# A change to a kernel

A Trainium2 kernel in Tile. Each change is traced through the code before it is run; then its result is given, and at the end why.

## The inputs

From the reference program:

~~~python
D_MODEL = 1024
BATCH = 1
SEQ = 1024
DEPTH = 2
DEC_BATCH = 1
DEC_SEQ = 64
PAST_LEN = 512
CHUNK = 64
PLE_DIM = 256
EPS = 1e-6
NEG_INF = -1e30
Q_BLOCK = 128
MLA_HEADS = 8
MLA_NOPE = 64
MLA_ROPE = 32
MLA_V = 64
MLA_Q_RANK = 256
MLA_KV_RANK = 128
MLA_WIDTH = MLA_HEADS * MLA_V
ROPE_THETA = 10000.0
POOL_WINDOWS = (2, 4, 8, 16)
POOL_GROUP_DIM = 64
POOL_WIDTH = 4 * POOL_GROUP_DIM
POOL_HIST = 15
CA_HEADS = 4
CA_HEAD_DIM = 64
CA_WIDTH = CA_HEADS * CA_HEAD_DIM
CA_LEFT_CHUNKS = 8
CA_WINDOW = CA_LEFT_CHUNKS * CHUNK
CA_MAX_REL = 128
N_BRANCH = 3
IN_SIZES = (MLA_Q_RANK, MLA_KV_RANK + MLA_ROPE, MLA_WIDTH, POOL_WIDTH, POOL_WIDTH, 3 * CA_WIDTH, CA_WIDTH, N_BRANCH * D_MODEL)
IN_TOTAL = MLA_Q_RANK + MLA_KV_RANK + MLA_ROPE + MLA_WIDTH + 2 * POOL_WIDTH + 4 * CA_WIDTH + N_BRANCH * D_MODEL
kernel_name = "hybrid_stream_mla_pool_chunkattn_step"
~~~

The reference program's inputs, by name, type and shape:

~~~text
x_prompt: float32 [1, 1024, 1024]
x_sample: float32 [1, 64, 1024]
cache_mla_ckv: float32 [2, 1, 512, 128]
cache_mla_krope: float32 [2, 1, 512, 32]
cache_ca_k: float32 [2, 1, 512, 4, 64]
cache_ca_v: float32 [2, 1, 512, 4, 64]
state_pool: float32 [2, 1, 15, 256]
p_prompt: float32 [2, 1, 1024, 256]
p_sample: float32 [2, 1, 64, 256]
norm_in: float32 [2, 1024]
w_in: float32 [2, 1024, 5536]
mla_q_norm: float32 [2, 256]
mla_w_uq: float32 [2, 256, 768]
mla_kv_norm: float32 [2, 128]
mla_w_ukv: float32 [2, 128, 1024]
mla_qn_nope: float32 [2, 64]
mla_qn_rope: float32 [2, 32]
mla_kn_nope: float32 [2, 64]
mla_kn_rope: float32 [2, 32]
w_o_mla: float32 [2, 512, 1024]
pool_w: float32 [2, 4, 64, 64]
pool_scale: float32 [2, 256]
w_o_pool: float32 [2, 256, 1024]
ca_qn: float32 [2, 64]
ca_kn: float32 [2, 64]
ca_rel_bias: float32 [2, 4, 257]
w_o_ca: float32 [2, 256, 1024]
w_out: float32 [2, 1024, 1024]
ple_norm: float32 [2, 1024]
w_ple_gate: float32 [2, 1024, 1024]
w_ple_proj: float32 [2, 256, 1024]
~~~

## The kernel

This version passes the check below. Parts that the changes do not touch are left out, as marked.

~~~python
from contextlib import ExitStack
import numpy as np
import concourse.bacc as bacc
import concourse.bass as bass
import concourse.tile as tile
from concourse import mybir
from concourse.bass_utils import run_bass_kernel_spmd
F32 = mybir.dt.float32
F32R = mybir.dt.float32r
BF16 = mybir.dt.bfloat16
AF = mybir.ActivationFunctionType
ALU = mybir.AluOpType
AX = mybir.AxisListType
PSUM = bass.MemoryType.PSUM
DRAM = bass.MemoryType.DRAM
L = 2
T = 1088
H = T // 2
C = H // 2
KT = 1600
EPS = 1e-6
NEG = -1e30
Z_HQ, Z_CKV, Z_KR, Z_QC, Z_KC, Z_VC, Z_UB = 0, 2, 3, 4, 6, 8, 10
Z_GA, Z_GB, Z_GC, Z_MIX = 12, 16, 18, 20
NZ = 44
W_ORDER = (0, 4, 1, 5, 2, 6, 3, 7, 8, 9) + tuple(range(10, 22))
# ... lines 27 to 32 stand in the diff
    def __init__(self, src, out, begin=None, mid=None):
        self.src, self.out, self.begin, self.mid = src, out, begin, mid
class K:
    def __init__(self, nc, tc, d):
        self.nc, self.tc, self.d = nc, tc, d
        self.tasks = []
    @staticmethod
    def raw(ap):
        return ap.bitcast(F32) if ap.dtype == F32R else ap
# ... lines 42 to 48 stand in the diff
                return
            try:
# ... lines 51 to 56 stand in the diff
    def hi(self, out, src, e="a"):
        nc = self.nc
        if e == "a":
            nc.scalar.copy(out, src)
        elif e == "v":
            nc.vector.tensor_copy(out, src)
        else:
            nc.gpsimd.tensor_scalar(out, src, 1.0, 1.0, op0=ALU.mult, op1=ALU.mult)
    def lo(self, out, src, hi, e="v"):
        (self.nc.vector if e == "v" else self.nc.gpsimd).tensor_sub(out, src, hi)
    def split(self, src, hi, lo, eh="a", el="v"):
        self.hi(hi, src, eh)
        self.lo(lo, src, hi, el)
    def mm3(self, ps, wh, wl, xh, xl, first=True, last=True):
        mm = self.nc.tensor.matmul
        mm(ps, lhsT=wh, rhs=xh, start=first, stop=False)
        mm(ps, lhsT=wh, rhs=xl, start=False, stop=False)
        mm(ps, lhsT=wl, rhs=xh, start=False, stop=last)
    def pool(self, name, side="left", bufs=1, **kw):
        return self.tc.tile_pool(name=name, bufs=bufs, side=side, reuse_waits="tile", **kw)
    def setup(self, es):
        tc, nc, d = self.tc, self.nc, self.d
        c = es.enter_context(tc.tile_pool(name="const", bufs=1))
        dp = es.enter_context(tc.tile_pool(name="scratch", bufs=1, space=DRAM))
        self.pg = es.enter_context(tc.tile_pool(name="pg", bufs=2, space=PSUM))
        self.pn = es.enter_context(tc.tile_pool(name="pn", bufs=2, space=PSUM))
        self.po = es.enter_context(tc.tile_pool(name="po", bufs=2, space=PSUM))
        self.sw = c.tile([128, NS], F32, name="sw")
        self.ld(self.sw, d["sw"])
        self.gn, self.gh = [], []
        for l in range(L):
            g = c.tile([128, NG], F32, name=f"gn{l}")
            self.ld(g, d["gains"][l])
            gh = c.tile([128, NG], F32, name=f"gh{l}")
            nc.vector.tensor_scalar(gh, g, -0.5, None, op0=ALU.mult)
            nc.vector.tensor_scalar(gh[:, G_CQ:G_CQ + 1], g[:, G_CQ:G_CQ + 1], -0.0625, None, op0=ALU.mult)
            self.gn.append(g)
            self.gh.append(gh)
# ... lines 95 to 98 left out
        self.cp = es.enter_context(tc.tile_pool(name="chain", bufs=3))
# ... lines 100 to 115 left out
        self.cq_d = f("cq", [2, 2, 128, T], F32R)
        self.ck_d = f("ck", [2, 128, KT], F32R)
        self.kr_d = f("kr", [2, 32, KT], F32R)
        self.q_d = f("q", [8, 2, 96, T], F32R)
        self.k_d = f("k", [4, 2, 128, KT], F32R)
        self.qc_d = f("qc", [2, 2, 128, T], F32R)
        self.kc_d = f("kc", [2, 2, 128, KT], F32R)
        self.vc_d = f("vc", [128, 13, 4, 128], F32R)
# ... lines 124 to 128 left out
    def rstd(self, sqs, col, ng, dst, w=T):
        nc = self.nc
        nb = (w + 127) // 128
        n = nb * ng
        ps = self.pn.tile([128, 512], F32, tag="n", name="ms")
        for b in range(nb):
            c0 = min(b * 128, w - 128)
            for i, sq in enumerate(sqs):
                nc.tensor.matmul(ps[:, b * ng:(b + 1) * ng], lhsT=sq[:, c0:c0 + 128], rhs=self.sw[:, col:col + ng],
                                 start=i == 0, stop=i == len(sqs) - 1)
        yield
        ch = self.cp.tile([128, 3, 32], F32, tag="chain", name="chain")
        r0, a, r = (ch[:, i, :n] for i in range(3))
        nc.scalar.activation(r0, ps[:, :n], AF.Abs_reciprocal_sqrt, bias=self.eps)
        nc.vector.tensor_mul(a, r0, r0)
        nc.vector.scalar_tensor_tensor(a, ps[:, :n], EPS, a, op0=ALU.add, op1=ALU.mult)
        nc.vector.scalar_tensor_tensor(r, a, 3.0, r0, op0=ALU.subtract, op1=ALU.mult)
        yield
        pt = self.pn.tile([128, 512], F32, tag="n", name="rT")
        nc.tensor.transpose(pt[:n, :128], r, self.ident)
        rt = self.cp.tile([32, 128], F32, tag="rt", name="rt")
        nc.vector.tensor_copy(rt[:n], pt[:n, :128])
        rd = self.dp.tile([ng, w], F32, name=f"rd{self.nr}")
        self.nr += 1
        m = nb - 1
        self.ld(rd[:, :m * 128].rearrange("g (b c) -> b g c", c=128), rt[:m * ng])
        self.ld(rd[:, m * 128:], rt[m * ng:n, m * 128 - (w - 128):])
        for g in range(ng):
            p = 128 // ng
            self.ld(dst[g * p:(g + 1) * p], rd[g:g + 1].to_broadcast([p, w]))
        yield
    def bop_tiles(self, pool):
        self.bop = {n: tuple(pool.tile([128, 4, H], F32R, name=f"{n}{s}") for s in "hl") for n in BOPS}
    def operand(self, n, f, kbs, eh, el):
        nc = self.nc
        for i, kb in enumerate(kbs):
            b11, b12, b21, b22 = f[kb]
            src = {"B11": b11, "T1": b12, "T2": b22, "B21": b21, "B22": b22, "T3": b11, "T4": b21}[n]
# ... lines 167 to 172 left out
            h, lo = self.bop[n]
            self.split(src, h[:, kb], lo[:, kb], eh[i % len(eh)], el[i % len(el)])
# ... lines 175 to 186 left out
    def quarters(a, b):
        return a[:, :H], a[:, H:], b[:, :H], b[:, H:]
    def gemm_pools(self, es):
        self.wp = es.enter_context(self.pool("wp", self.G))
    def gemm(self, pairs):
        nc, wp = self.nc, self.wp
        raw, wop, tmp = {}, {}, {}
        N = len(pairs)
        LA = 2
        def load(p, kh):
            if p < N:
                r = wp.tile([128, 4, 256], F32, tag="wraw", name="wraw", bufs=self.nraw)
                self.ld(r, pairs[p].src(kh))
                raw[p, kh] = r
        def prep(i):
# ... lines 202 to 204 left out
            a11, a21 = raw[p, 0][:, :, :128], raw[p, 0][:, :, 128:]
            a12, a22 = raw[p, 1][:, :, :128], raw[p, 1][:, :, 128:]
# ... lines 207 to 211 left out
            if n == "S2":
                t("S1", "S1", a21, a22, nc.vector.tensor_add)
                src = t("S2", "S2", tmp["S1"], a11, nc.vector.tensor_sub)
            elif n == "S3":
                src = t("S3", "S3", a11, a21, nc.vector.tensor_sub)
            elif n == "S4":
                src = t("S4", "S3", a12, tmp["S2"], nc.vector.tensor_sub)
            elif n == "S1":
                src = tmp["S1"]
            else:
                src = {"A11": a11, "A12": a12, "A22": a22}[n]
            hl = wp.tile([128, 2, 4, 128], F32R, tag="wop", name="wop", bufs=3)
            self.split(src, hl[:, 0], hl[:, 1], "a", "g" if j in (2, 4, 5) else "v")
# ... lines 225 to 233 left out
        for p, pair in enumerate(pairs):
# ... lines 235 to 238 left out
            for j in range(7):
                hl = wop.pop(p * 7 + j)
                bh, bl = self.bop[BOPS[j]]
                ps = self.pg.tile([128, 2, 512], F32, tag="g", name="g")
# ... lines 243 to 275 left out
    def half(t, ti):
        return t[:, ti * H:(ti + 1) * H].rearrange("p (a c) -> p a c", a=2)
# ... lines 278 to 325 left out
    def w_pairs(self, l, begin):
        nc, d = self.nc, self.d
        gh, zd = self.gh[l], self.z_d[l]
# ... lines 329 to 337 left out
            return S["sp"].tile([128, T], dt, tag=tag, name=name)
        def store_hl(t, dsts, rows=slice(0, 128)):
            h, lo = tmp("hi", "zh", F32R), tmp("lo", "zl", F32R)
# ... lines 341 to 344 left out
        def norm(tiles, col, ng, gcol, dst):
            sqs = []
            for i, t in enumerate(tiles):
                sq = tmp("sq" if i == 0 else "r", "sq")
# ... lines 349 to 372 left out
        ptok, stok = slice(0, 1024), slice(1024, T)
        def keydst(dt, rows=slice(0, 128)):
            return [(dt[0][rows, :1024], dt[1][rows, :1024], ptok), (dt[0][rows, 1536:], dt[1][rows, 1536:], stok)]
        def values(j, t):
            for b0, nb in ((0, 4), (4, 4), (12, 1)):
                ps = self.pn.tile([128, 4, 128], F32, tag="n", name="vt")
                for b in range(nb):
                    c0 = 960 if b0 == 12 else (b0 + b) * 128
                    nc.tensor.transpose(ps[:, b], t[:, c0:c0 + 128], self.ident)
                yield
                h = tmp("hi", "vh", F32R)[:, :1024].rearrange("p (b h c) -> p b h c", b=4, h=2)
                p0 = 64 if b0 == 12 else 0
                if p0:
                    nc.gpsimd.memset(h[:64, :nb].bitcast(F32), 0.0)
                src = ps[p0:, :nb].rearrange("p b (h c) -> p b h c", h=2)
                self.split(src, h[p0:, :nb, :, :64], h[p0:, :nb, :, 64:])
                self.st(self.vc_d[l][:, b0:b0 + nb, 2 * j:2 * j + 2], h[:, :nb])
                yield
        def caches():
            for j in range(2):
                t = tmp("sq", "kcache")
                self.ld(t[:, :512], d["cak_c"][l, j])
                yield
                h, lo = tmp("hi", "zh", F32R), tmp("lo", "zl", F32R)
                self.split(t[:, :512], h[:, :512], lo[:, :512], "a", "g")
                self.st(self.kc_d[l][j, 0][:, 1024:1536], h[:, :512])
                self.st(self.kc_d[l][j, 1][:, 1024:1536], lo[:, :512])
                yield
            t = tmp("sq", "ckvcache")
# ... lines 402 to 404 left out
            h, lo = tmp("hi", "zh", F32R), tmp("lo", "zl", F32R)
            self.split(t[:, :512], h[:, :512], lo[:, :512], "a", "g")
            self.split(t[64:96, 512:1024], h[64:96, 512:1024], lo[64:96, 512:1024], "a", "g")
            for i, x in enumerate((h, lo)):
# ... lines 409 to 411 left out
            t = tmp("sq", "vcache")[:, :1024].rearrange("p (b h c) -> p b h c", b=4, h=4)
            self.ld(t, d["cav_c"][l])
            yield
            for i in range(2):
                h = tmp("hi", "vh", F32R)[:, :1024].rearrange("p (b h c) -> p b h c", b=2, h=4)
                self.split(t[:, 2 * i:2 * i + 2], h[..., :64], h[..., 64:], "a", "g")
                self.st(self.vc_d[l][:, 8 + 2 * i:10 + 2 * i], h)
                yield
        def done(k):
            a, b = z.pop(k), z.pop(k + 1)
            if k == Z_HQ:
                def dst(i, t):
                    store_hl(t, [(self.cq_d[l][0, i], self.cq_d[l][1, i], slice(0, T))])
                self.tasks.append(norm([a, b], S_256, 1, G_Q, dst))
            elif k == Z_CKV:
# ... lines 427 to 429 left out
                def dst2(i, t):
                    self.st(d["krope"][l], t[64:96])
                    store_hl(t, keydst(self.kr_d[l], slice(0, 32)), slice(64, 96))
                self.tasks.append(norm([a], S_128, 1, G_KV, dst1))
                self.tasks.append(norm([b], S_QH, 2, G_KR, dst2))
            elif k in (Z_QC, Z_KC):
                for j, t in enumerate((a, b)):
                    def dst(_, t, j=j):
# ... lines 438 to 440 left out
                        else:
                            store_hl(t, [(self.qc_d[l][j, 0], self.qc_d[l][j, 1], slice(0, T))])
                    self.tasks.append(norm([t], S_64, 2, G_CQ if k == Z_QC else G_CK, dst))
            else:
                for j, t in enumerate((a, b)):
                    if k == Z_VC:
                        self.st(d["cav"][l][j], t)
                        self.tasks.append(values(j, t))
                    else:
                        self.st(zd[k + j], t)
        def out(k, mi, ti, op, ps, sb):
            m = k + mi
            if m not in z:
                z[m] = S["sp"].tile([128, T], F32, tag="z", name="z", bufs=4)
            o = self.half(z[m], ti)
            nc.vector.tensor_tensor(o, sb, ps, op=op)
            nc.gpsimd.tensor_mul(o, o, self.half(self.r, ti))
# ... lines 458 to 463 left out
            if (mi, ti) == (0, 1):
                done(k)
        def pair(i, p):
            return Pair(lambda kh: d["win"][l, p, kh], lambda *a: out(2 * p, *a), start if i == 0 else None,
                        lambda j: self.fill(2))
        return [pair(i, p) for i, p in enumerate(W_ORDER)], lambda: S["es"].close()
    def finish(self, xo, x, m, ti, l, gcol):
        c = slice(ti * H, ti * H + H)
        self.st(xo[m][:, c], x[m][:, c])
        self.sumsq(x[m], (m, ti) in ((0, 0), (4, 1)), ti)
        self.late.append(lambda e="g": self.gain(x[m][:, c], l, gcol, m, e))
    def gains(self, j):
        while len(self.late) > (2 if j < 6 else 3):
# ... lines 477 to 480 left out
    def out_pairs(self, l):
# ... lines 482 to 489 left out
        def out(p, mi, ti, op, ps, sb):
            o = self.half(x[p + 4 * mi], ti)
# ... lines 492 to 494 left out
            self.finish(self.xa_d[l], x, p + 4 * mi, ti, l, G_PLE)
# ... lines 496 to 501 left out
    def ple_pairs(self, l):
# ... lines 503 to 506 left out
        def new(src):
            t = self.xp.tile([128, T], F32, tag="x", name="x", bufs=8)
            self.ld(t, src)
# ... lines 510 to 516 left out
        def out(p, mi, ti, op, ps, sb):
# ... lines 518 to 520 left out
            nc.vector.tensor_mul(t, t, self.half(self.r, ti))
            nc.scalar.activation(t, t, AF.Sigmoid)
            g, o = self.half(pp[m], ti), self.half(x[m], ti)
            nc.vector.tensor_mul(g, g, t)
            nc.gpsimd.tensor_add(o, o, g)
            if last:
                self.st(xo[m][:, ti * H:(ti + 1) * H], x[m][:, ti * H:(ti + 1) * H])
            else:
                self.finish(xo, x, m, ti, l + 1, G_IN)
# ... lines 530 to 549 left out
        return [Pair(lambda kh, p=p: d["wpg"][l, p, kh], lambda *a, p=p: out(p, *a), lambda p=p: begin(p),
                     mid if p == 3 else None) for p in range(4)], next_begin
    def attention(self, units, look=2):
        pv = []
        n = len(units)
        for i in range(n + look + 1):
            t = units[i - look] if look <= i < n + look else None
# ... lines 557 to 563 stand in the diff
                t.transposes(0)
            if i < n:
                units[i].exp()
            if t:
                t.transposes(4)
# ... lines 569 to 597 stand in the diff
        def norm():
            nc.vector.reciprocal(st[:, 3:4], st[:, 2:3])
            nc.gpsimd.tensor_scalar(u.p[:, :n], u.p[:, :n], st[:, 3:4], 1.0, op0=ALU.mult, op1=ALU.mult)
        u.norm = norm
    def unit(self, u, blocks, n, grp, qb, v, o, r0):
# ... lines 603 to 608 stand in the diff
            if samp:
                u.end()
        u.weigh = weigh
    def transp(self, p, bb, cols, grp, samp, half):
        if not bb:
            return
        nc = self.nc
        w = 64 if samp else 128
        o = 0 if samp else 128 * half
        ps = self.pn.tile([128, 4, 128], F32, tag="n", name="pT")
        for j, c0 in enumerate(cols):
            nc.tensor.transpose(ps[:, j], p[:, c0:c0 + 128], self.ident)
        for b in bb:
            if b // 4 not in grp:
                grp[b // 4] = self.sp.tile([128, 4, 2, 256], F32R, tag="PT", name="PT", bufs=4)
            grp.setdefault("have", {}).setdefault(b, set()).add(half)
        j = 0
        while j < len(bb):
            m = min(len(bb) - j, 4 - bb[j] % 4)
            t = grp[bb[j] // 4][:, bb[j] % 4:bb[j] % 4 + m]
            self.split(ps[:, j:j + m, 128 - w:], t[:, :, 0, o:o + w], t[:, :, 1, o:o + w], "a", "v")
            j += m
    def weigh(self, grp, v, o, r0, c0, w):
        nc = self.nc
        have = grp["have"]
        if w == 256:
            for b, hs in have.items():
                if len(hs) == 1:
                    z = 128 * (1 - next(iter(hs)))
                    nc.gpsimd.memset(grp[b // 4][:, b % 4, :, z:z + 128].bitcast(F32), 0.0)
        ps = self.po.tile([128, 512], F32, tag="o", name="pv")
        bl = sorted(have)
        for i, b in enumerate(bl):
            t = grp[b // 4]
# ... lines 643 to 647 left out
        nc.vector.tensor_add(o[r0:r0 + 64, c0:c0 + w], ps[:64, :w], t[:64, :w])
    def gated(self, l, o, gate, i):
        g = self.sp.tile([128, T], F32, tag="gate", name="gate", bufs=1)
# ... lines 651 to 654 left out
    def ca_units(self, l):
        nc, d, sp = self.nc, self.d, self.sp
        hd, ot, vt = {}, {}, {}
        def load(h):
            if h > 3:
                return self.mla_load(0)
            r, j = slice(64 * (h % 2), 64 * (h % 2) + 64), h // 2
# ... lines 662 to 678 stand in the diff
        def unit(h, qb, grp):
            u = Unit()
            samp = qb == 8
            blocks = list(range(8, 13)) if samp else list(range(max(0, qb - 4), qb + 1))
            n = 576 if samp else 128 * len(blocks)
            nb = 2 if n > 512 else 1
            w = n // nb
            k0 = 1024 if samp else 128 * blocks[0]
            q0 = 960 if samp else 128 * qb
            def o():
                if h // 2 not in ot:
                    ot[h // 2] = sp.tile([128, T], F32, tag="o", name="o", bufs=2)
                return ot[h // 2]
            def end():
                if h % 2:
# ... lines 694 to 700 stand in the diff
                        load(0)
                    load(h + 1)
                q, k1, k2, bp, bs = hd[h]
                ps = self.pg.tile([128, 2, 512], F32, tag="g", name="S")
                for kk in (k1, k2):
# ... lines 706 to 712 stand in the diff
                                               op0=ALU.add, scale=1.0, scalar=-3e38, op1=ALU.max, accum_out=st[:, 0:1])
                self.softmax(u, s[:, :n], n, 0, st, 1.0)
            u.scores = scores
            return u
        units = []
        for h in range(4):
            grp = None
            for qb in range(9):
                if qb % 2 == 0:
                    grp = {}
                units.append(unit(h, qb, grp))
        return units
    def mla_load(self, h):
        if h > 7:
            return
        l, sp = self.l, self.sp
        while self.ready["k"] <= h // 2 or self.ready["q"] <= h:
            self.fill()
        j, i = h // 2, h % 2
        t = []
        for n, (a, tag) in enumerate(((T, "Q0"), (T, "Q1"), (KT, "K0"), (KT, "K1"))):
            x = sp.tile([128, a], F32R, tag=tag, name=tag)
            if n < 2:
                self.ld(x[0:96], self.q_d[l][h, n])
            else:
# ... lines 738 to 767 stand in the diff
        scale = float(np.float32(96.0) ** np.float32(-0.5))
        self.l = l
        ot = {}
        class Unit:
            pass
        def unit(h, qb, grp):
            u = Unit()
            samp = qb == 8
            blocks = list(range(8, 13)) if samp else list(range(qb + 1))
            n = 576 if samp else 128 * len(blocks)
            nb = 2 if n > 512 else 1
            w = n // nb
            k0 = 1024 if samp else 0
            q0 = 960 if samp else 128 * qb
            def o():
                if h // 2 not in ot:
                    ot[h // 2] = sp.tile([128, T], F32, tag="o", name="o", bufs=2)
                return ot[h // 2]
            def end():
                if h % 2:
                    j = h // 2
# ... lines 789 to 798 stand in the diff
                ps = self.pg.tile([128, 2, 512], F32, tag="g", name="S")
                ww = max(w, 256)
                for i, (q, k) in enumerate(((qh, kh), (qh, kl), (ql, kh))):
                    for c in range(nb):
                        nc.tensor.matmul(ps[:, c, :ww], lhsT=q[0:96, q0:q0 + 128], rhs=k[0:96, k0 + c * w:k0 + c * w + ww],
                                         start=i == 0, stop=i == 2 and (samp or c < nb - 1))
                if not samp:
                    nc.tensor.matmul(ps[:, nb - 1, w - 64:w], lhsT=self.mq, rhs=self.mk, start=False, stop=True)
                st = sp.tile([128, 4], F32, tag="st", name="st", bufs=4)
                pv = ps[:, :nb, :w]
                nc.vector.tensor_reduce(st[:, 0:1], pv, axis=AX.XY, op=ALU.max)
                self.softmax(u, pv, n, nb, st, scale)
            u.scores = scores
            return u
        units = []
        for h in range(8):
            grp = None
            for qb in range(9):
                if qb % 2 == 0:
                    grp = {}
                units.append(unit(h, qb, grp))
# ... lines 820 to 825 stand in the diff
            s2 = es.enter_context(self.pool("s2e", self.B, 2))
            yield from self.ple_proj(l, s2)
        while self.ready["o"] < 2:
            yield
        with ExitStack() as es:
            s2 = es.enter_context(self.pool("s2b", self.B, 2))
            yield from self.merge_bc(l, s2)
    def keys(self, l, sp):
# ... lines 834 to 840 stand in the diff
            self.ld(ck[i], self.ck_d[l][i])
        yield
        pend = []
        def apply(j, t, r):
            nc.vector.tensor_mul(t, t, r)
            for c in (slice(0, 800), slice(800, KT)):
                h = sp.tile([128, 800], F32R, tag="h", name="kh", bufs=2)
                lo = sp.tile([128, 800], F32R, tag="h", name="kl", bufs=2)
                self.split(t[:, c], h, lo, "a", "g")
                self.ld(self.k_d[l][j, 0][:, c], h)
                self.ld(self.k_d[l][j, 1][:, c], lo)
                yield
# ... lines 853 to 869 stand in the diff
            yield from self.rstd([sq], S_64, 2, r, KT)
            pend = [apply(j, t, r)]
        for f in pend:
            yield from f
    def queries(self, l, sp):
        nc, d = self.nc, self.d
        cq = [sp.tile([128, 2, T], F32R, tag=f"cq{i}", name="cq", bufs=1) for i in range(2)]
        for i in range(2):
            for j in range(2):
                self.ld(cq[i][:, j], self.cq_d[l][i, j])
        gcs = sp.tile([128, T], F32, tag="gcs", name="gcs", bufs=1)
        self.ld(gcs, d["cs"])
        nc.vector.tensor_scalar(gcs, gcs, self.gh[l][:, G_QH:G_QH + 1], None, op0=ALU.mult)
        yield
        pend = []
        def apply(h, t, r):
            nc.gpsimd.tensor_mul(t, t, r)
            rot = sp.tile([128, T], F32, tag="sq", name="rot", bufs=2)
# ... lines 888 to 898 stand in the diff
            yield
        for h in range(8):
            wr = sp.tile([128, 2, 128], F32, tag="wr", name="wr")
# ... lines 902 to 922 stand in the diff
    def pool_branch(self, l, sp):
        nc, d = self.nc, self.d
        zd = self.z_d[l]
        W = 1120
        for j in range(2):
            u = sp.tile([128, W], F32, tag="pu", name="pu")
# ... lines 929 to 935 left out
            g = sp.tile([128, T], F32, tag="pg", name="pgate")
# ... lines 937 to 940 left out
            def dbl(dst, src, s, p0=0):
                nc.gpsimd.tensor_add(dst[p0:, s:], src[p0:, s:], src[p0:, :W - s])
                nc.scalar.copy(dst[p0:, :s], src[p0:, :s])
# ... lines 944 to 958 left out
            nc.vector.scalar_tensor_tensor(pl[:, :1024], b[:, 16:1040], sc, u[:, 16:1040], op0=ALU.mult, op1=ALU.subtract)
            nc.vector.scalar_tensor_tensor(pl[:, 1024:], b[:, 1056:], sc, u[:, 1056:], op0=ALU.mult, op1=ALU.subtract)
# ... lines 961 to 963 left out
            hi = sp.tile([128, T], F32R, tag="ph", name="ph")
            lo = sp.tile([128, T], F32R, tag="plo", name="plo")
            self.split(pl, hi, lo, "a", "g")
            wr = sp.tile([128, 128], F32, tag="pw", name="pw")
            self.ld(wr, d["poolw"][l, j])
            wh = sp.tile([128, 2, 128], F32R, tag="pwh", name="pwh")
            self.split(wr, wh[:, 0], wh[:, 1])
            yield
            yield
            o = sp.tile([128, T], F32, tag="po", name="po")
            for c0, c1 in CH3:
                ps = self.po.tile([128, 512], F32, tag="o", name="pbm")
                self.mm3(ps[:, :c1 - c0], wh[:, 0], wh[:, 1], hi[:, c0:c1], lo[:, c0:c1])
                nc.vector.scalar_tensor_tensor(o[:, c0:c1], ps[:, :c1 - c0], self.gn[l][:, G_PS + j:G_PS + j + 1],
                                               g[:, c0:c1], op0=ALU.mult, op1=ALU.mult)
                yield
            self.ld(self.mbo_d[l][j], o)
    def merge_bc(self, l, sp):
        nc, d = self.nc, self.d
        zd = self.z_d[l]
        for ti in range(2):
            tc_ = slice(ti * H, ti * H + H)
            hl = []
            for j in range(4):
                t = sp.tile([128, H], F32, tag="of", name="of")
                self.ld(t, (self.mbo_d[l][j] if j < 2 else self.o_d[l][j - 2])[:, tc_])
                h = sp.tile([128, H], F32R, tag=f"oh{j}", name="oh", bufs=1)
                lo = sp.tile([128, H], F32R, tag=f"ol{j}", name="ol", bufs=1)
                self.split(t, h, lo, "a", "g")
                hl.append((h, lo))
                yield
            for m in range(8):
                wr = sp.tile([128, 4, 128], F32, tag="wr", name="wr")
                self.ld(wr, d["wbc"][l, m])
                g1 = sp.tile([128, H], F32, tag="g1", name="g1")
                self.ld(g1, zd[Z_MIX + 8 + m][:, tc_])
                g2 = sp.tile([128, H], F32, tag="g2", name="g2")
                self.ld(g2, zd[Z_MIX + 16 + m][:, tc_])
                w = sp.tile([128, 2, 4, 128], F32R, tag="w", name="w")
                self.split(wr, w[:, 0], w[:, 1])
                yield
                for g, b in ((g1, 0), (g2, 2)):
                    for c in range(2):
                        cc = slice(c * C, c * C + C)
                        ps = self.po.tile([128, 512], F32, tag="o", name="mps")
                        for k in (b, b + 1):
                            self.mm3(ps[:, :C], w[:, 0, k], w[:, 1, k], hl[k][0][:, cc], hl[k][1][:, cc], k == b, k == b + 1)
                        nc.vector.tensor_mul(g[:, cc], g[:, cc], ps[:, :C])
# ... lines 1012 to 1014 left out
    def ple_proj(self, l, sp):
        nc, d = self.nc, self.d
        for ti in range(2):
            tc_ = slice(ti * H, ti * H + H)
            hl = []
            for j in range(2):
                t = sp.tile([128, H], F32, tag="of", name="pf")
                self.ld(t, d["p"][l, j][:, tc_])
                h = sp.tile([128, H], F32R, tag=f"oh{j}", name="ph", bufs=1)
                lo = sp.tile([128, H], F32R, tag=f"ol{j}", name="pl", bufs=1)
                self.split(t, h, lo, "a", "g")
                hl.append((h, lo))
                yield
            for m in range(8):
                wr = sp.tile([128, 2, 128], F32, tag="wr", name="wr")
                self.ld(wr, d["wpp"][l, m])
                w = sp.tile([128, 2, 2, 128], F32R, tag="w", name="w")
                self.split(wr, w[:, 0], w[:, 1])
                o = sp.tile([128, H], F32, tag="g1", name="o")
                yield
                for c in range(2):
                    cc = slice(c * C, c * C + C)
                    ps = self.po.tile([128, 512], F32, tag="o", name="pps")
                    for k in range(2):
                        self.mm3(ps[:, :C], w[:, 0, k], w[:, 1, k], hl[k][0][:, cc], hl[k][1][:, cc], k == 0, k == 1)
                    nc.scalar.copy(o[:, cc], ps[:, :C])
                yield
                self.ld(self.pp_d[l][m][:, tc_], o)
    def last_pair(self, l):
        self.mg = ExitStack()
        self.mg.enter_context(self.pool("pad", self.B)).tile([128, 1024], F32, name="pad")
        op = self.mg.enter_context(self.pool("ohl", self.B))
        hl = []
        for j in range(4):
            h = op.tile([128, T], F32R, name=f"oh{j}")
            lo = op.tile([128, T], F32R, name=f"ol{j}")
            if j < 3:
                t = self.sp.tile([128, T], F32, tag="of", name="of", bufs=1)
# ... lines 1053 to 1055 left out
            self.split(t, h, lo, "a", "v")
            hl.append((h, lo))
        return hl
    def merge(self, l, hl):
        nc, d = self.nc, self.d
        zd = self.z_d[l]
        sp = self.mg.enter_context(self.pool("mg", self.B, 2))
        f = {}
        tl = {}
        def load(m):
            wr = sp.tile([128, 4, 128], F32, tag="wr", name="wr")
            self.ld(wr, d["woa"][l, m])
# ... lines 1068 to 1072 left out
            self.split(wr, w[:, 0], w[:, 1])
# ... lines 1074 to 1076 left out
        for i, m in enumerate(order):
# ... lines 1078 to 1080 left out
            for ti in range(2):
                ps = self.pg.tile([128, 2, 512], F32, tag="g", name="mps")
                for k in range(4):
                    for c in range(2):
                        cc = slice(ti * H + c * C, ti * H + (c + 1) * C)
                        self.mm3(ps[:, c, :C], w[:, 0, k], w[:, 1, k], hl[k][0][:, cc], hl[k][1][:, cc], k == 0, k == 3)
                nc.vector.tensor_tensor(self.half(g, ti), self.half(g, ti), ps[:, :, :C], op=ALU.mult)
                nc.gpsimd.tensor_add(self.half(mb, ti), self.half(mb, ti), self.half(g, ti))
# ... lines 1089 to 1092 left out
def program(nc, tc, d):
    with ExitStack() as es:
        k = K(nc, tc, d)
        k.setup(es)
        k.late = []
        k.nraw = 2
        bes, ges = ExitStack(), ExitStack()
        def pools():
            k.gemm_pools(ges)
            k.xes = ExitStack()
            k.xp = k.xes.enter_context(k.pool("x", k.G))
        k.B, k.O, k.G = "left", "right", "right"
        k.bop_tiles(bes.enter_context(k.pool("bop", k.B)))
        pools()
        pairs, close = k.w_pairs(0, k.start)
        k.gemm(pairs)
        k.drain()
        for l in range(L):
# ... lines 1111 to 1117 stand in the diff
            k.G = k.B
            k.B, k.O = k.O, k.B
            pools()
            pairs = k.out_pairs(l)
            ple, nb = k.ple_pairs(l)
            pairs += ple
            if l < L - 1:
                w, close = k.w_pairs(l + 1, nb)
# ... lines 1126 to 1133 left out
def pack(i):
# ... lines 1135 to 1151 left out
    qr = f["mla_qn_rope"]
    g[:, :, G_QH] = np.concatenate([f["mla_qn_nope"], qr, rot32(qr)], 1)
    g[:, :, G_KN] = np.concatenate([f["mla_kn_nope"]] * 2, 1)
# ... lines 1155 to 1163 left out
    sw[:64, S_64] = sw[64:, S_64 + 1] = sw[:64, S_QH] = 1.0 / 64
    sw[64:96, S_QH + 1] = 1.0 / 32
# ... lines 1166 to 1208 left out
    bs = np.zeros((L, 4, 128, 576), np.float32)
    bs[:, :, 64:] = rb[:, :, np.clip(kk - qq, -128, 128) + 128]
    o["bias_s"] = bs
# ... lines 1212 to 1214 left out
def unpack(r):
# ... lines 1216 to 1219 left out
    ckv, kr, ck, cv = tok(r["ckv"]), tok(r["krope"]), tok(r["cak"]), tok(r["cav"])
    pool = lambda a: ca(a.reshape(L, 256, 15).transpose(0, 2, 1)[:, None])
    return (ca(y[None, :1024]), ca(y[None, 1024:]),
            ca(ckv[:, :, :1024]), ca(kr[:, :, :1024]), ca(hd(ck[:, :, 512:1024])), ca(hd(cv[:, :, 512:1024])), pool(r["poolp"]),
            ca(ckv[:, :, 1024:]), ca(kr[:, :, 1024:]), ca(hd(ck[:, :, 1024:])), ca(hd(cv[:, :, 1024:])), pool(r["pools"]))
# ... lines 1225 to 1234 left out
~~~

## The check

Each version is built for the chip and then run in the instruction-level simulator with its race detector on. The run must end, and the outputs must be finite and agree with the reference within bounds. A version can fail by a data race, a semaphore race, a deadlock, NaN or inf, wrong values, a read of memory that it has not written, or a refusal by the build. The simulator fills memory that was never written with NaN and refuses most reads of bytes that still belong to an earlier tile. Tile gives a tile its slot at its first write; tiles of one tag take their slots in the order in which the code first writes them, while other ready work may be reordered; a deadlock over slots is found when the kernel is built.

## Change 1, to the kernel above

~~~diff
--- before.py
+++ after.py
@@ -27,6 +27,7 @@
 G_IN, G_PLE, G_Q, G_KV, G_KR, G_QH, G_KN, G_CQ, G_CK, G_PS, NG = 0, 8, 16, 18, 19, 20, 21, 22, 23, 24, 26
 S_1024, S_256, S_128, S_64, S_QH, NS = 0, 1, 2, 3, 5, 7
 CH3 = ((0, 364), (364, 728), (728, T))
+RATE_CA, RATE_MLA = 0.3, 0.17
 PROD = ("A11", "S2", "A12", "S3", "S1", "A22", "S4")
 BOPS = ("B11", "T2", "B21", "T3", "T1", "T4", "B22")
 class Pair:
@@ -42,7 +43,7 @@
     def ld(self, out, in_):
         self.nc.sync.dma_start(out=self.raw(out), in_=self.raw(in_))
     def st(self, out, in_):
-        self.nc.gpsimd.dma_start(out=self.raw(out), in_=self.raw(in_))
+        self.nc.sync.dma_start(out=self.raw(out), in_=self.raw(in_))
     def fill(self, n=1):
         for _ in range(n):
             if not self.tasks:
@@ -51,6 +52,11 @@
                 next(self.tasks[0])
             except StopIteration:
                 self.tasks.pop(0)
+    def pace(self, x):
+        self.due += x * self.rate
+        n = int(self.due)
+        self.due -= n
+        self.fill(n)
     def drain(self):
         while self.tasks:
             self.fill()
@@ -557,7 +563,7 @@
             todo, pv = pv, []
             if i < n:
                 units[i].scores()
-                self.fill(self.nfill)
+                self.pace(units[i].work)
             for f in todo:
                 f()
             if t:
@@ -569,29 +575,23 @@
             if i < n:
                 units[i].norm()
             if t:
-                self.fill(self.nfill)
+                self.pace(t.work)
             if t and t.last:
                 pv.append(t.weigh)
     def attn_phase(self, l):
         with ExitStack() as es:
             self.heads = {}
             self.ready = {"k": 0, "q": 0, "o": 0}
-            with self.pool("s2k", self.B, 2) as sk, self.pool("s2q", self.B, 2) as sq:
-                a = [self.keys(l, sk), self.queries(l, sq)]
-                while a:
-                    for g in list(a):
-                        try:
-                            next(g)
-                        except StopIteration:
-                            a.remove(g)
             self.sp = es.enter_context(self.pool("at", self.O, 2))
             self.tasks.append(self.stream2(l))
+            self.due, self.rate = 0, RATE_CA
             self.attention(self.ca_units(l) + self.mla_units(l))
             self.drain()
             return self.last_pair(l)
     def softmax(self, u, s, n, nb, st, scale):
         nc = self.nc
-        u.p = self.sp.tile([128, 1024], F32, tag="P", name="P", bufs=3)
+        if not hasattr(u, "p"):
+            u.p = self.sp.tile([128, 1024], F32, tag="P", name="P", bufs=3)
         v = u.p[:, :n].rearrange("p (a c) -> p a c", a=nb) if nb else u.p[:, :n]
         nc.vector.tensor_scalar(st[:, 1:2], st[:, 0:1], -scale, None, op0=ALU.mult)
         u.exp = lambda: nc.scalar.activation(v, s, AF.Exp, bias=st[:, 1:2], scale=scale, accum_out=st[:, 2:3])
@@ -603,6 +603,7 @@
         samp = qb == 8
         cols = [min(128 * i, n - 128) for i in range(len(blocks))]
         u.last = samp or qb % 2 == 1
+        u.work = len(blocks)
         u.transposes = lambda i: self.transp(u.p, blocks[i:i + 4], cols[i:i + 4], grp, samp, qb % 2)
         def weigh():
             self.weigh(grp, v, o(), r0, 1024 if samp else 256 * (qb // 2), 64 if samp else 256)
@@ -662,17 +663,16 @@
             q = sp.tile([128, T], F32R, tag="Q0", name="Q")
             k1 = sp.tile([128, KT], F32R, tag="K0", name="K1")
             k2 = sp.tile([128, KT], F32R, tag="K1", name="K2")
-            bp = sp.tile([128, 640], F32, tag="bp", name="bp", bufs=1)
-            bs = sp.tile([128, 576], F32, tag="bs", name="bs", bufs=1)
+            bp = sp.tile([128, 640], F32, tag="bp", name="bp")
+            bs = sp.tile([128, 576], F32, tag="bs", name="bs")
             for i, (qr, kk) in enumerate(((slice(0, 64), k1), (slice(64, 128), k2))):
                 self.ld(q[qr], self.qc_d[l][j, i][r])
                 self.ld(kk[0:64], self.kc_d[l][j, i][r])
                 self.ld(kk[64:128], self.kc_d[l][j, i][r])
             self.ld(bp, d["bias_p"][l, h])
             self.ld(bs, d["bias_s"][l, h])
-            if h % 2 == 0:
-                vt[j] = sp.tile([128, 13, 2, 128], F32R, tag="V", name="V", bufs=2)
-                self.ld(vt[j], self.vc_d[l][:, :, h:h + 2])
+            vt[h] = sp.tile([128, 13, 128], F32R, tag="V", name="V")
+            self.ld(vt[h], self.vc_d[l][:, :, h])
             hd[h] = (q, k1, k2, bp, bs)
         class Unit:
             pass
@@ -694,7 +694,7 @@
                     self.gated(l, ot[h // 2], self.z_d[l][Z_GC + h // 2], h // 2)
                     self.ready["o"] += 1
             u.end = end
-            self.unit(u, blocks, n, grp, qb, lambda b: vt[h // 2][:, b, h % 2], o, 64 * (h % 2))
+            self.unit(u, blocks, n, grp, qb, lambda b: vt[h][:, b], o, 64 * (h % 2))
             def scores():
                 if qb == 0:
                     if h == 0:
@@ -706,7 +706,7 @@
                     for c in range(nb):
                         nc.tensor.matmul(ps[:, c, :w], lhsT=q[:, q0:q0 + 128], rhs=kk[:, k0 + c * w:k0 + (c + 1) * w],
                                          start=kk is k1, stop=kk is k2)
-                s = sp.tile([128, 640], F32, tag="s", name="s")
+                s = u.p = sp.tile([128, 1024], F32, tag="P", name="P", bufs=3)
                 st = sp.tile([128, 4], F32, tag="st", name="st", bufs=4)
                 v3 = lambda t: t.rearrange("p (a c) -> p a c", a=nb)
                 nc.vector.tensor_tensor_reduce(out=v3(s[:, :n]), in0=ps[:, :nb, :w], in1=v3(bs if samp else bp[:, 640 - n:]),
@@ -738,30 +738,30 @@
                 self.ld(x[0:64], self.k_d[l][j, n - 2][64 * i:64 * i + 64])
                 self.ld(x[64:96], self.kr_d[l][n - 2])
             t.append(x)
-        if i == 0:
-            self.vt = getattr(self, "vt", {})
-            self.vt[j] = self.values(l, j)
+        v = self.values(l, h)
+        self.vt[h] = v
         self.heads[h] = t
-    def values(self, l, j):
+    def values(self, l, h):
         nc, sp = self.nc, self.sp
-        if j == 0:
+        if h == 0:
+            self.vt = {}
             self.ckf = sp.tile([128, KT], F32, tag="ckf", name="ckf", bufs=1)
             self.ld(self.ckf[:, :1024], self.d["ckv"][l][:, :1024])
             self.ld(self.ckf[:, 1024:1536], self.d["ckv_c"][l])
             self.ld(self.ckf[:, 1536:], self.d["ckv"][l][:, 1024:])
             self.wv = sp.tile([128, 512], F32, tag="wv", name="wv", bufs=1)
             self.ld(self.wv, self.d["wukv"][l][:, 512:])
-        v = sp.tile([128, 13, 2, 128], F32R, tag="V", name="V", bufs=2)
+        v = sp.tile([128, 13, 128], F32R, tag="V", name="V")
         nc.gpsimd.memset(v[0:64, 12].bitcast(F32), 0.0)
-        for b0, nb in ((0, 4), (4, 4), (8, 4), (12, 1)):
-            ps = self.po.tile([128, 4, 128], F32, tag="o", name="vps")
+        for b0, nb in ((0, 8), (8, 5)):
+            ps = self.po.tile([128, 8, 64], F32, tag="o", name="vps")
             for b in range(nb):
                 c0 = min((b0 + b) * 128, KT - 128)
-                nc.tensor.matmul(ps[:, b], lhsT=self.ckf[:, c0:c0 + 128], rhs=self.wv[:, j * 128:(j + 1) * 128],
+                nc.tensor.matmul(ps[:, b], lhsT=self.ckf[:, c0:c0 + 128], rhs=self.wv[:, h * 64:(h + 1) * 64],
                                  start=True, stop=True)
-            p0 = 64 if b0 == 12 else 0
-            src = ps[p0:, :nb].rearrange("p b (h c) -> p b h c", h=2)
-            self.split(src, v[p0:, b0:b0 + nb, :, :64], v[p0:, b0:b0 + nb, :, 64:])
+            for b1, b2, p0 in ((b0, min(b0 + nb, 12), 0), (12, b0 + nb, 64)):
+                if b1 < b2:
+                    self.split(ps[p0:, b1 - b0:b2 - b0], v[p0:, b1:b2, :64], v[p0:, b1:b2, 64:])
         return v
     def mla_units(self, l):
         nc, d, sp = self.nc, self.d, self.sp
@@ -789,10 +789,10 @@
                     self.gated(l, ot[j], self.z_d[l][Z_GA + j], 2 + j if j < 3 else None)
                     self.oa3 = ot[j]
             u.end = end
-            self.unit(u, blocks, n, grp, qb, lambda b: self.vt[h // 2][:, b, h % 2], o, 64 * (h % 2))
+            self.unit(u, blocks, n, grp, qb, lambda b: self.vt[h][:, b], o, 64 * (h % 2))
             def scores():
-                if qb == 0:
-                    self.nfill = 1
+                if h == 0 and qb == 0:
+                    self.rate = RATE_MLA
                 if qb == 1:
                     self.mla_load(h + 1)
                 qh, ql, kh, kl = self.heads[h]
@@ -820,6 +820,10 @@
         return units
     def stream2(self, l):
         with ExitStack() as es:
+            yield from self.keys(l, es.enter_context(self.pool("s2k", self.B, 2)))
+        with ExitStack() as es:
+            yield from self.queries(l, es.enter_context(self.pool("s2q", self.B, 2)))
+        with ExitStack() as es:
             s2 = es.enter_context(self.pool("s2p", self.B, 1))
             yield from self.pool_branch(l, s2)
         with ExitStack() as es:
@@ -834,7 +838,7 @@
         nc, d = self.nc, self.d
         ck = [sp.tile([128, KT], F32R, tag=f"ck{i}", name="ck", bufs=1) for i in range(2)]
         w = sp.tile([128, 2, 512], F32R, tag="w", name="w", bufs=1)
-        wr = sp.tile([128, 512], F32, tag="wr", name="wr", bufs=1)
+        wr = sp.tile([128, 800], F32, tag="h", name="wr", bufs=2)[:, :512]
         self.ld(wr, d["wukv"][l][:, :512])
         self.split(wr, w[:, 0], w[:, 1], "a", "g")
         for i in range(2):
@@ -853,17 +857,16 @@
             self.ready["k"] += 1
         for j in range(4):
             t = sp.tile([128, KT], F32, tag="t", name="kt", bufs=2)
-            sq = sp.tile([128, KT], F32, tag="sq", name="ksq", bufs=2)
+            sq = sp.tile([128, KT], F32, tag="sq", name="ksq", bufs=1)
             m = slice(j * 128, j * 128 + 128)
-            for c0 in (0, 800):
-                ps = self.pg.tile([128, 2, 512], F32, tag="g", name="kps")
-                for c in range(2):
-                    cc = slice(c0 + 400 * c, c0 + 400 * c + 400)
-                    self.mm3(ps[:, c, :400], w[:, 0, m], w[:, 1, m], ck[0][:, cc], ck[1][:, cc])
-                v2 = lambda x: x[:, c0:c0 + 800].rearrange("p (a c) -> p a c", a=2)
-                nc.scalar.activation(v2(sq), ps[:, :, :400], AF.Square)
-                nc.vector.tensor_scalar(v2(t), ps[:, :, :400], self.gh[l][:, G_KN:G_KN + 1], None, op0=ALU.mult)
-                yield
+            for c0 in range(0, KT, 400):
+                ps = self.po.tile([128, 512], F32, tag="o", name="kps")
+                cc = slice(c0, c0 + 400)
+                self.mm3(ps[:, :400], w[:, 0, m], w[:, 1, m], ck[0][:, cc], ck[1][:, cc])
+                nc.scalar.activation(sq[:, cc], ps[:, :400], AF.Square)
+                nc.vector.tensor_scalar(t[:, cc], ps[:, :400], self.gh[l][:, G_KN:G_KN + 1], None, op0=ALU.mult)
+                if c0 == 400 or c0 == 1200:
+                    yield
             for f in pend:
                 yield from f
             r = sp.tile([128, KT], F32, tag="r", name="kr", bufs=2)
@@ -888,11 +891,11 @@
             nc.scalar.copy(rot[64:96], t[96:128])
             yield
             nc.vector.tensor_add(t[64:96], t[64:96], rot[64:96])
-            hi = sp.tile([128, T], F32R, tag="h", name="qh", bufs=3)
+            hi = sp.tile([128, T], F32R, tag="h", name="qh", bufs=2)
             self.hi(hi[:96], t[:96], "a")
             self.ld(self.q_d[l][h, 0], hi[:96])
             yield
-            lo = sp.tile([128, T], F32R, tag="h", name="ql", bufs=3)
+            lo = sp.tile([128, T], F32R, tag="h", name="ql", bufs=2)
             nc.vector.tensor_sub(lo[:96], t[:96], hi[:96])
             self.ld(self.q_d[l][h, 1], lo[:96])
             self.ready["q"] += 1
@@ -902,21 +905,20 @@
             self.ld(wr, d["wuq"][l, h])
             w = sp.tile([128, 2, 2, 128], F32R, tag="w", name="w")
             self.split(wr, w[:, 0], w[:, 1])
-            t = sp.tile([128, T], F32, tag="t", name="qt", bufs=3)
+            t = sp.tile([128, T], F32, tag="t", name="qt", bufs=2)
             sq = sp.tile([128, T], F32, tag="sq", name="qsq", bufs=2)
-            for ti in range(2):
-                ps = self.pg.tile([128, 2, 512], F32, tag="g", name="qps")
-                for c in range(2):
-                    cc = slice(ti * H + c * C, ti * H + c * C + C)
-                    for k in range(2):
-                        self.mm3(ps[:, c, :C], w[:, 0, k], w[:, 1, k], cq[0][:, k, cc], cq[1][:, k, cc], k == 0, k == 1)
-                nc.scalar.activation(self.half(sq, ti), ps[:, :, :C], AF.Square)
-                nc.vector.tensor_mul(self.half(t, ti), ps[:, :, :C], self.half(gcs, ti))
-                yield
-            r = sp.tile([128, T], F32, tag="r", name="qr", bufs=2)
-            yield from self.rstd([sq], S_QH, 2, r)
+            for c0, c1 in CH3:
+                ps = self.po.tile([128, 512], F32, tag="o", name="qps")
+                cc, n = slice(c0, c1), c1 - c0
+                for k in range(2):
+                    self.mm3(ps[:, :n], w[:, 0, k], w[:, 1, k], cq[0][:, k, cc], cq[1][:, k, cc], k == 0, k == 1)
+                nc.scalar.activation(sq[:, cc], ps[:, :n], AF.Square)
+                nc.vector.tensor_mul(t[:, cc], ps[:, :n], gcs[:, cc])
+                yield
             for f in pend:
                 yield from f
+            r = sp.tile([128, T], F32, tag="r", name="qr", bufs=1)
+            yield from self.rstd([sq], S_QH, 2, r)
             pend = [apply(h, t, r)]
         for f in pend:
             yield from f
@@ -1111,7 +1113,6 @@
             close()
             ges.close()
             bes.close()
-            k.nfill = 2
             hl = k.attn_phase(l)
             k.bop_tiles(bes.enter_context(k.pool("bop", k.O)))
             k.merge(l, hl)
~~~

### Trace

1. Hunks in order.
 - `RATE_CA, RATE_MLA` are added. `st` moves from the gpsimd queue to sync. `pace` turns unit work into `fill` calls.
 - `attention` calls `pace(units[i].work)` and `pace(t.work)`.
 - `attn_phase` drops the up-front run of `keys` and `queries`, which become the first stages of `stream2`.
 - `softmax` keeps an existing `u.p`. The CA scores write straight into tag "P".
 - CA `bp` and `bs` go to two buffers. V becomes per head, `[128, 13, 128]`, tag "V", pool default count.
 - `mla_load` calls `values(l, h)` for every head. `values` uses two PSUM tiles `[128, 8, 64]` of tag "o" instead of four of `[128, 4, 128]`.
 - `keys` and `queries` use `po` tiles one bank at a time, with fewer SBUF buffers.

2. `st` on sync. `self.nc.sync.dma_start(out=self.raw(out), in_=self.raw(in_))` makes no cast, because `raw` gives F32 on both sides, so the sync queue may carry it. The semaphores come from the framework's dependency tracking, so moving queues removes no hand-written wait. This closes.

3. `pace`. `self.due, self.rate = 0, RATE_CA` is set before `attention`, and `u.work = len(blocks)` is set in `unit`. First unit: work 1, due 0.3, n = 0. An MLA unit of 8 blocks adds 1.36. Every name is written before its first read. At the end `self.drain()` finishes what is left.

4. Can `mla_load` spin for ever? `while self.ready["k"] <= h // 2 or self.ready["q"] <= h: self.fill()` needs `stream2` to advance. `keys` comes first, then `queries`, and neither waits for "o"; the `while self.ready["o"] < 2: yield` loop stands later in `stream2`. For h = 0 the loop ends after all of `keys` and the first `apply` of `queries`. No endless Python loop.

5. CA scores into "P". `s = u.p = sp.tile([128, 1024], ..., bufs=3)`, at most 640 columns used; then `u.exp` runs in place over `s[:, :n]` and `norm` scales it. With look 2, the P tiles of units i, i-1 and i-2 are live while unit i's scores are written; P of i-3 had its transposes in the previous iteration. Three slots suffice, and `transposes` uses only `pn`. Closes.

6. `values` shapes. `[128, 8, 64]` F32 is 2048 bytes, one bank. For b0 = 8, nb = 5: the splits are (8, 12, p0 0) and (12, 13, p0 64). For b0 = 0: (0, 8, 0), and (12, 8) is skipped. Block 12 has c0 = min(1536, 1472) = 1472, so partitions 64 to 127 hold tokens 1536 to 1599, and `memset(v[0:64, 12])` fills the rest. Each matmul has `start=True`; per the Trainium skill's PSUM page that clears written-bits over the bank and not data, and the columns are disjoint with no accumulation after. The values are right.

7. `queries` with `r` at bufs=1: `for f in pend: yield from f` now precedes the new `r`, so the old `r` has been read by then in code order. `t` at 2 and `h` at 2 likewise rotate with later writes coming after earlier reads. In `keys`, `wr` of tag "h" is read by the split before `kh` and `kl` need the slots. Closes.

8. V lifetimes, CA side. `self.pool("at", self.O, 2)` gives tag "V" two slots, now one per head. `load(h + 1)` runs in `scores` of (h, 0). At unit 9 = (1, 0), V of head 2 wants the slot of head 0. Which reads of V0 are still to come? In iteration 9 t is unit 7 = (0, 7); its `weigh` is appended at the end and runs as `todo` in iteration 10; that of unit 8 runs in iteration 11. So the DMA into V2 stands before two readers of V0 in the code. The DMA waits for the slot, while those `weigh` calls need P, PT and `po`, none of which waits on V2. Other ready work may pass it, so here it is a delay and no cycle.

9. V lifetimes at the hand-over. At unit 27 = (3, 0), `load(4)` returns `self.mla_load(0)`, which calls `values(l, 0)`. The two V slots hold CA heads 2 and 3, so the new V needs head 2's slot. In iteration 27 t is unit 25 = (2, 7): its `weigh` runs in iteration 28, and that of (2, 8) in iteration 29. Both read `vt[2][:, b]` and come later in the code than `values`.

10. What does `values` hold meanwhile? Its matmuls write `ps = self.po.tile([128, 8, 64], F32, tag="o", name="vps")` twice. They need only `ckf` and `wv`, not V, so both tiles are first written as soon as slots come free. `po` was opened with `bufs=2`, so the two vps tiles take both slots of tag "o". Their only readers are the `self.split(ps[...], v[...], v[...])` copies, which write V and therefore wait for its slot.

11. That slot is released only after `weigh` of (2, 7) and (2, 8). Each of them takes `ps = self.po.tile([128, 512], F32, tag="o", name="pv")`; that of (2, 7) is the third tile of tag "o", after the two vps. Could pv be written ahead of vps? Tiles of one tag are first written in code order, and `units[i].scores()` stands before `for f in todo: f()`, so no.

12. The cycle: pv(2, 7) needs a "o" slot; that needs a vps tile released; that needs the split into the new V; that needs CA V2 released; that needs pv(2, 7). Could the splits go elsewhere, or V have a third slot? The tile call is `sp.tile([128, 13, 128], F32R, tag="V", name="V")` with no bufs. The `fill` calls in `mla_load` stand before `values`, so their `po` tiles are ahead in order and free nothing in the cycle. The body of `weigh` that multiplies by `v(b)` is partly left out, but `v` is passed only for that use.

13. How did the old code avoid it? V held a pair, so MLA pair 0 took the slot of CA pair 0, whose last `weigh` belongs to (1, 8), run in iteration 19, well before unit 27. The new per-head rotation with the same two slots loses that distance. The cycle returns in each MLA head: `mla_load(h + 1)` at (h, 1) needs V of h-1 while `weigh` of (h-1, 7) and (h-1, 8) is still to come.

14. Space. `keys` or `queries` now live beside "at". Roughly, "at" needs about 137 KB and `queries` about 58 KB, near 196 KB against 208 KiB usable, but the constants are left out, so the total cannot be formed. A refusal for space is possible and unsupported.

15. Weighing. The slot cycle between tags "V" and "o" at CA head 3, unit 0 follows from printed lines and holds on every schedule; it is met at build, before any value is computed. Expected: a deadlock reported over slots. A space refusal is the remaining, weaker alternative.

Verdict before the run: it deadlocks (chance of passing: 6 in 100).

### Result

The version deadlocked.

~~~text
DeadlockException: Deadlock detected!
Tile V_7109 (needed by I-7110, InstMemset from kernel.py::755) is waiting for a slot of tag 'V' (without tag= or offset=, a tile's tag is its name) of pool 'at' (bufs=2); all of that tag's slots are held by V_6196, V_6675.
Tile gate_8526 (needed by I-8527, InstDMACopy from kernel.py::44) is waiting for a slot of tag 'gate' (without tag= or offset=, a tile's tag is its name) of pool 'at' (bufs=1); all of that tag's slots are held by gate_7707.
Tile K0_7603 (needed by I-7604, InstDMACopy from kernel.py::44) is waiting for a slot of tag 'K0' (without tag= or offset=, a tile's tag is its name) of pool 'at' (bufs=2); all of that tag's slots are held by K0_7097, K1_6663.
Tile K1_7606 (needed by I-7607, InstDMACopy from kernel.py::44) is waiting for a slot of tag 'K1' (without tag= or offset=, a tile's tag is its name) of pool 'at' (bufs=2); all of that tag's slots are held by K1_7100, K2_6664.
Tile w_7585 (needed by I-7586, InstTensorCopy from kernel.py::66) is waiting for a slot of tag 'w' (without tag= or offset=, a tile's tag is its name) of pool 's2q' (bufs=2); all of that tag's slots are held by w_7230, w_7392.
Tile Q0_7599 (needed by I-7600, InstDMACopy from kernel.py::44) is waiting for a slot of tag 'Q0' (without tag= or offset=, a tile's tag is its name) of pool 'at' (bufs=2); all of that tag's slots are held by Q0_7093, Q_6662.
Tile pv_7180 (needed by I-7181, InstMatmult from kernel.py::645) is waiting for a slot of tag 'o' of pool 'po' (bufs=2); all of that tag's slots are held by vps_7111, vps_7122.
Tile PT_7260 (needed by I-7315, InstMemset from kernel.py::639) is waiting for a slot of tag 'PT' (without tag= or offset=, a tile's tag is its name) of pool 'at' (bufs=4); all of that tag's slots are held by PT_7073, PT_7074, PT_7201, PT_7207.
[cut]
~~~

## Trying a fix

Steps 9 to 13: V_7109 is MLA head 0's V, held off by V_6196 and V_6675 (CA heads 2, 3); pv_7180 waits behind vps_7111 and vps_7122. Loading at `qb == 3`, after the preceding head's last `weigh`, cures both rotations without step 14's space risk.

~~~diff
--- before.py
+++ after.py
@@ -697,7 +697,7 @@
             self.unit(u, blocks, n, grp, qb, lambda b: vt[h][:, b], o, 64 * (h % 2))
             def scores():
-                if qb == 0:
-                    if h == 0:
-                        load(0)
+                if qb == 0 and h == 0:
+                    load(0)
+                if qb == 3:
                     load(h + 1)
                 q, k1, k2, bp, bs = hd[h]
@@ -794,5 +794,5 @@
                 if h == 0 and qb == 0:
                     self.rate = RATE_MLA
-                if qb == 1:
+                if qb == 3:
                     self.mla_load(h + 1)
                 qh, ql, kh, kl = self.heads[h]
~~~

The last `weigh` of head h-1 runs as `todo` in the iteration of (h, 2), so at (h, 3) the slot that the next V takes has no reader left in code order, while head h+1 is still loaded before its first scores. No buffer grows. What remains is the space total that the left-out constants hide, or a fault in the streamed `keys` and `queries` that the deadlock covered; their printed rotations look sound. Chance of passing: 83 in 100.

The patched version passed the check.

The run confirms that the version now builds and agrees with the reference, but it tested both hunks together, and the patched version was not run on a chip. The fault is cured. Given up is lead: Q, K and bias loads need not have moved, yet stand three units later in code order in CA, two in MLA. "without step 14's space risk" overstates: the patch adds no space; the new pools' risk remained until this run.

## Why change 1 failed

The rule that decides it, from the slot statement under the check: tiles of one tag are first written in code order, so a reader's PSUM tile cannot pass earlier ones whose release depends on that reader. The earlier kernel was protected by V per pair: MLA pair 0 took CA pair 0's slot, whose last `weigh`, that of (1, 8), was written in iteration 20, before unit 27.

On a chip. The build stops while the instructions are being ordered, so no program exists and nothing reaches a chip.

The trace in hindsight. Steps 9 to 12 decided it. Step 13 is false in "run in iteration 19": (1, 8) is unit 17, is `t` in iteration 19, and its `weigh` runs as `todo` in 20, still before 27. Step 13 also says "in each MLA head": head 7 loads nothing, since `if h > 7:` returns, so only heads 0 to 6 would repeat it (not run). Step 5's "`transposes` uses only `pn`" is false too: `transp` also takes "PT" tiles from `self.sp`; this does not change the verdict. Step 14 was a guess on left-out sizes; the patched version keeps the same pools and buffer counts and passed, so space is settled.

To carry over. When a change makes a tile's slots come round sooner, find the last reader of the tile whose slot the new one takes. If that reader stands later in the code than the new tile's first write, check whether it needs a slot of any tag that cannot come free until the new tile is written.
